# A change to a kernel

A Trainium2 kernel in Tile. Each change is traced through the code before it is run; then its result is given, and at the end why.

## The inputs

From the reference program:

~~~python
D_MODEL = 1024
BATCH = 1
SEQ = 1024
DEPTH = 1
A_WIDTH = D_MODEL // 2
A_HEAD = 64
A_HEADS = A_WIDTH // A_HEAD
A_DECAY_RANK = 64
A_ICLR_RANK = 64
A_GATE_RANK = 128
GN_EPS = 64e-5
B_WIDTH = D_MODEL // 2
B_BLOCKS = 8
B_BLOCK = B_WIDTH // B_BLOCKS
CONV_WIDTH = 4
LRU_C = 8.0
IN_COLS = 3 * A_WIDTH + 2 * B_WIDTH + 2 * D_MODEL
N_GROUPS = 4
EXPERTS_PER_GROUP = 8
N_EXPERTS = N_GROUPS * EXPERTS_PER_GROUP
TOP_K = 2
D_EXPERT = 256
EPS = 1e-6
kernel_name = 'hybrid_rwkv7_rglru_hmoe_adaln'
~~~

## The kernel

This version passes the check below. Parts that the changes do not touch are left out, as marked.

~~~python
import math
from contextlib import ExitStack
import numpy as np
import concourse.bass as bass
import concourse.tile as tile
from concourse import mybir
F32 = mybir.dt.float32
F32R = mybir.dt.float32r
BF = mybir.dt.bfloat16
I32 = mybir.dt.int32
AF = mybir.ActivationFunctionType
OP = mybir.AluOpType
AX = mybir.AxisListType
PSUM = bass.MemoryType.PSUM
DRAM = bass.MemoryType.DRAM
NRAW = 8
C0 = math.exp(-0.5)
EPS = 1e-6
# ... lines 19 to 25 stand in the diff
    VOFF[_n] = (_o, _w)
    _o += _w
NV = _o
def layout(inp):
    f = {k: np.asarray(v) for k, v in inp.items()}
    cols = lambda v: np.ascontiguousarray(v.reshape(-1, 128).T)
    mu = f["mu_rkv"][0]
    parts = {
        "mu_r": cols(mu[:512]), "mu_k": cols(mu[512:1024]), "mu_v": cols(mu[1024:]),
        "mu_wag": cols(f["mu_wag"][0].reshape(-1)),
        "w0": cols(f["w0"][0]), "a0": cols(f["a0"][0]), "k_k": cols(f["k_k"][0]),
        "k_a": cols(f["k_a"][0]), "r_k": cols(f["r_k"][0].reshape(-1)),
# ... lines 38 to 45 stand in the diff
    out = {}
    out["vec"] = np.concatenate([parts[n] for n, _ in VEC], axis=1)
# ... lines 48 to 55 stand in the diff
    out["wl2"] = np.concatenate([f["w2"][0], f["a2"][0]], axis=0)
    out["g2"] = f["g2"][0]
    wg = np.stack([f["w_rgate"][0], f["w_igate"][0]])
# ... lines 59 to 65 stand in the diff
    w13 = np.concatenate([f["w1e"][0].reshape(32, 8, 128, 256), f["w3e"][0].reshape(32, 8, 128, 256)], axis=3)
    w13 = w13.transpose(0, 2, 1, 3).reshape(32, 128, 4096)
    w2e = f["w2e"][0].reshape(32, 2, 128, 1024).transpose(0, 2, 1, 3).reshape(32, 128, 2048)
    out["we"] = np.concatenate([w13, w2e], axis=2)
    return {k: np.ascontiguousarray(v) for k, v in out.items()}
class Stop(Exception):
    pass
def build(tc, A, out, dump=None, stop=None):
    with ExitStack() as top:
        try:
            _build(tc, A, out, dump or {}, stop, top)
        except Stop:
            pass
def _build(tc, A, out, dump, stop, top):
    nc = tc.nc
    V, S, T, P, Y = nc.vector, nc.scalar, nc.tensor, nc.gpsimd, nc.sync
    def dmp(name, ap, idx=slice(None)):
        if name in dump:
            Y.dma_start(dump[name][idx], ap)
    def pool(name, bufs, space=None, side=None):
        kw = {} if space is None else dict(space=space)
        if side is not None:
            kw["side"] = side
        return tc.tile_pool(name=name, bufs=bufs, reuse_waits="tile", **kw)
    const = top.enter_context(pool("const", 1))
    front = top.enter_context(ExitStack())
    wpool = front.enter_context(pool("wpool", 2))
    psum = front.enter_context(pool("psum", 1, PSUM))
    dram = top.enter_context(tc.tile_pool(name="dram", bufs=2, space=DRAM))
    vec = const.tile([128, NV], F32, name="vec")
    Y.dma_start(vec, A["vec"])
    def col(name, i):
        o, w = VOFF[name]
        return vec[:, o + i:o + i + 1]
    def cols(name):
        o, w = VOFF[name]
        return vec[:, o:o + w]
    rel = const.tile([128, 128], F32, name="rel")
    P.iota(rel, pattern=[[1, 128]], base=0, channel_multiplier=-1, allow_small_or_imprecise_dtypes=True)
    ident = const.tile([128, 128], F32, name="ident")
    V.tensor_scalar(ident, rel, 0.0, None, op0=OP.is_equal)
# ... lines 107 to 136 left out
    P.iota(xinit, pattern=[[-4, 8], [1, 32]], base=0, channel_multiplier=0,
           allow_small_or_imprecise_dtypes=True)
    V.tensor_scalar(xinit, xinit, qcol, 0.0, op0=OP.subtract, op1=OP.is_equal)
    epsc = const.tile([128, 4], F32, name="epsc")
    V.memset(epsc[:, 0:1], EPS)
    V.memset(epsc[:, 1:2], 1.0)
    V.memset(epsc[:, 2:3], -1.0)
# ... lines 144 to 148 left out
        V.tensor_scalar(yi, x.bitcast(I32), 1, None, op0=OP.arith_shift_right)
# ... lines 150 to 155 left out
    der = const.tile([128, 80], F32, name="der")
    dcol = {}
    dn = [0]
    def derive(name, n):
        dcol[name] = der[:, dn[0]:dn[0] + n]
        dn[0] += n
        return dcol[name]
    V.tensor_scalar(derive("om_rkv", 12), vec[:, VOFF["mu_r"][0]:VOFF["mu_r"][0] + 12], -1.0, 1.0,
                    op0=OP.mult, op1=OP.add)
    V.tensor_scalar(derive("om_wag", 24), cols("mu_wag"), -1.0, 1.0, op0=OP.mult, op1=OP.add)
    V.tensor_scalar(derive("w0h", 4), cols("w0"), 0.5, None, op0=OP.mult)
    V.tensor_scalar(derive("a0h", 4), cols("a0"), 0.5, None, op0=OP.mult)
    V.tensor_scalar(derive("nkk", 4), cols("k_k"), -1.0, None, op0=OP.mult)
    V.tensor_scalar(derive("kkh", 4), cols("k_k"), 0.5, None, op0=OP.mult)
    V.tensor_scalar(derive("brh", 4), cols("b_r"), 0.5, None, op0=OP.mult)
    V.tensor_scalar(derive("bih", 4), cols("b_i"), 0.5, None, op0=OP.mult)
    V.tensor_scalar(derive("kah", 4), cols("k_a"), 0.5, None, op0=OP.mult)
    V.tensor_scalar(derive("kam", 4), cols("k_a"), -0.5, 1.0, op0=OP.mult, op1=OP.add)
    hpool = front.enter_context(pool("hpool", 1))
    hh = [hpool.tile([128, 1024], F32R, name=f"hh{k}") for k in range(8)]
    hl = [hpool.tile([128, 1024], F32R, name=f"hl{k}") for k in range(8)]
    def split_w(raw, pl, bufs=2):
        n = raw.shape[1]
        h = pl.tile([128, 512], F32R, name="wh", bufs=bufs)
        l = pl.tile([128, 512], F32R, name="wl", bufs=bufs)
# ... lines 181 to 214 stand in the diff
        S.activation(sq, xT[:, k], AF.Square)
        for hf in range(2):
            T.matmul(ssp[hf], ones, sq[:, hf * 512:hf * 512 + 512], start=(k == 0), stop=(k == 7))
    rstd = p0.tile([128, 1024], F32, name="rstd")
    for hf in range(2):
# ... lines 220 to 243 stand in the diff
        V.tensor_scalar(xT[:, k], xT[:, k], G1[:, k:k + 1], modc[:, 0, k:k + 1], op0=OP.mult, op1=OP.add)
        S.copy(hh[k], xT[:, k])
        V.tensor_sub(hl[k], xT[:, k], hh[k].bitcast(F32))
        dmp("h", xT[:, k], (slice(None), k))
    def proj(chunks, hf, ps):
        n = 8
        for k in range(n):
            wh, wl = chunks[k // 4]
            o = (k % 4) * 128
            sl = slice(hf * 512, hf * 512 + 512)
            T.matmul(ps, wh[:, o:o + 128], hh[k][:, sl], start=(k == 0), stop=False)
            T.matmul(ps, wh[:, o:o + 128], hl[k][:, sl], start=False, stop=False)
            T.matmul(ps, wl[:, o:o + 128], hh[k][:, sl], start=False, stop=(k == n - 1))
    def load_block(src, pl=wpool, nr=2, nb=2):
        ch = []
        for i in range(2):
            raw = pl.tile([128, 512], F32, name="wr", bufs=nr)
            Y.dma_start(raw, src[:, i * 512:i * 512 + 512])
            ch.append(split_w(raw, pl, nb))
        return ch
    def pj():
        return psum.tile([128, 512], F32, name="pj", bufs=1)
    banks = iter(("pj", "pg", "aq0", "aq1", "tp", "u1", "u2", "st"))
# ... lines 267 to 272 left out
    for k in range(8):
        for b in range(2):
            for n in range(2):
                wh, wl = lw[b, n, k // 4]
                o = (k % 4) * 128
                for hf in range(2):
                    ps, sl = lps[b, n, hf], slice(hf * 512, hf * 512 + 512)
                    T.matmul(ps, wh[:, o:o + 128], hh[k][:, sl], start=(k == 0), stop=False)
                    T.matmul(ps, wh[:, o:o + 128], hl[k][:, sl], start=False, stop=False)
                    T.matmul(ps, wl[:, o:o + 128], hh[k][:, sl], start=False, stop=(k == 7))
    p0s.close()
    gp = front.enter_context(pool("gp", 2))
    wfil = front.enter_context(pool("wfil", 2))
# ... lines 286 to 297 left out
    for b, dst in ((0, twa), (1, sg)):
        for hf in range(2):
# ... lines 300 to 304 left out
    S.activation(sg, sg, AF.Tanh, scale=0.5)
    V.tensor_scalar(sg, sg, 0.5, 0.5, op0=OP.mult, op1=OP.add)
# ... lines 307 to 310 left out
    yad = dram.tile([4, 128, 1024], F32, name="yad", bufs=1)
# ... lines 312 to 318 left out
    def rkv_block(blk, mu_name, p, om):
        mu = col(mu_name, p)
        dst = full.tile([128, 1024], F32, name=mu_name[-1] + "s", bufs=2 if mu_name == "mu_v" else 1)
        ch = load_block(A["win"][blk])
        cc = None
        for hf in range(2):
# ... lines 325 to 334 left out
    def inv_bcast(pss, eps):
# ... lines 336 to 339 left out
        for j in range(4):
            for h in range(2):
                T.matmul(pin[64 * h:64 * h + 64, j], inv[:, 2 * j + h:2 * j + h + 1].to_broadcast([128, 64]),
                         ident, start=True, stop=True)
# ... lines 344 to 356 left out
    def rwkv_prepare(pd, hf):
        p, wl2, ks, rs, vs = (pd[n] for n in ("p", "wl2", "ks", "rs", "vs"))
        tsl = slice(hf * 512, hf * 512 + 512)
        ps = pj()
# ... lines 361 to 368 left out
        S.activation(EP, u, AF.Exp, scale=-C0)
        S.activation(u, u, AF.Exp, scale=C0)
# ... lines 371 to 373 left out
        ps = pj()
        T.matmul(ps, wl2[64:128], twa[64:128, tsl], start=True, stop=True)
        tha = tmp.tile([128, 512], F32, name="tha")
        S.activation(tha, ps, AF.Tanh, scale=0.5, bias=dcol["a0h"][:, p:p + 1])
# ... lines 378 to 393 left out
        S.activation(tha, tha, AF.Identity, scale=dcol["kah"][:, p:p + 1], bias=dcol["kam"][:, p:p + 1])
# ... lines 395 to 403 left out
        pab = [psum.tile([128, 512], F32, name=f"aq{h}") for h in range(2)]
        for J in range(4):
            for h in range(2):
                hs = slice(64 * h, 64 * h + 64)
# ... lines 408 to 423 left out
        X = unit.tile([128, 8, 32], F32, name="X")
# ... lines 425 to 440 left out
    def unit_pre(q, J):
        hf, d2, AR, BT, KT, BH, KH, XB = (q[n] for n in ("hf", "d2", "AR", "BT", "KT", "BH", "KH", "XB"))
# ... lines 443 to 445 left out
        for h in range(2):
            hs = slice(64 * h, 64 * h + 64)
# ... lines 448 to 458 left out
        ptp = psum.tile([128, 4, 128], F32, name="tp")
# ... lines 460 to 497 left out
    def unit_steps(q, J, pre):
# ... lines 499 to 503 left out
        bank = psum.tile([128, 512], F32, name="st")
        pst = bank[:, 0:256].rearrange("p (c v) -> p c v", c=4)
        py = bank[:, 256:384]
# ... lines 507 to 513 left out
        for c in range(4):
            for h in range(2):
                hs = slice(64 * h, 64 * h + 64)
                T.matmul(pst[hs, c], Ms[hs, c], St[hs], start=False, stop=True, skip_group_check=True)
# ... lines 518 to 523 left out
            for h in range(2):
                hs = slice(64 * h, 64 * h + 64)
                T.matmul(py[hs, 32 * c:32 * c + 32], St[hs], RQ[hs, 32 * c:32 * c + 32], start=False, stop=True,
                         skip_group_check=True)
            St = Sn
        S.copy(q["yt"][:, J * 128:J * 128 + 128], py)
        pd["St"] = St
    def rwkv_finish(q):
        pd, hf, rk, yt = (q[n] for n in ("pd", "hf", "rk", "yt"))
        p, vs, g2 = pd["p"], pd["vs"], pd["g2"]
        tsl = slice(hf * 512, hf * 512 + 512)
        dmp("wkv", yt, (p, slice(None), tsl))
        yo = tmp.tile([128, 512], F32, name="u")
        S.activation(yo, yt, AF.Square)
# ... lines 538 to 541 left out
        V.scalar_tensor_tensor(yt, yt, col("lnx_g", p), pin.rearrange("p j t -> p (j t)"), op0=OP.mult, op1=OP.mult)
        pb = psum.tile([128, 512], F32, name="u1")
        T.matmul(pb, bo, rk, start=True, stop=True)
        V.tensor_mul(rk, pb, vs[:, tsl])
        V.scalar_tensor_tensor(yo, yt, col("lnx_b", p), rk, op0=OP.add, op1=OP.add)
        pg = psum.tile([128, 512], F32, name="u2")
        T.matmul(pg, g2, sg[:, tsl], start=True, stop=True)
        V.tensor_mul(yo, yo, pg)
        Y.dma_start(yad[p][:, tsl], yo)
        dmp("y_a", yo, (p, slice(None), tsl))
    gd = dram.tile([16, 128, 1024], F32, name="gd", bufs=1)
    gch = {}
    def gate_half(n, bank="pg"):
        g, hf = divmod(n, 2)
        if hf == 0:
# ... lines 557 to 593 stand in the diff
            fn(a)
            n -= 1
    def flush(n):
        while len(pend) > n:
            q, J, pre = pend.pop(0)
            unit_steps(q, J, pre)
            if J == 3:
                rwkv_finish(q)
# ... lines 602 to 608 left out
    prepare(0)
    for i in range(8):
        prepare(i + 1)
        for J in range(4):
            pend.append((Q[i], J, unit_pre(Q[i], J)))
            filler(-(-len(fill) // (32 - 4 * i - J)))
            flush(1)
# ... lines 616 to 621 stand in the diff
    Y.dma_start(wr, A["wr"])
    br = back.tile([128, 36], F32, name="br")
    Y.dma_start(br, A["br"][None, :].to_broadcast([128, 36]))
    MODS = ("gt1", "sh2", "sc2", "gt2")
# ... lines 626 to 632 stand in the diff
    yas = ExitStack()
    yap = yas.enter_context(pool("yap", 1, side="right"))
# ... lines 635 to 738 stand in the diff
    def pj3():
        return psum.tile([128, 512], F32, name="pj", bufs=4)
    rp = top.enter_context(pool("rp", 1))
    mg = p3.enter_context(pool("mg", 1))
    mh = [mg.tile([128, 1024], F32R, name=f"mh{d}") for d in range(8)]
# ... lines 744 to 789 stand in the diff
    lg, le = LG[:, :, 0:4], LG[:, :, 4:36].rearrange("p j (g e) -> p j g e", g=4)
    sm = rp.tile([128, 6, 8], F32, name="sm")
    OH = rp.tile([128, 2, 8, 4, 8], F32, name="OH")
    OHf = OH.rearrange("p a j g e -> p a j (g e)")
    Mb = rp.tile([128, 8, 32], BF, name="Mb")
    wts = rp.tile([128, 2, 8], F32, name="wts")
    ramp = rp.tile([128, 8], F32, name="ramp")
    P.iota(ramp, pattern=[[-1, 8]], base=8, channel_multiplier=0, allow_small_or_imprecise_dtypes=True)
    def choose(pl, j0, j1):
        nj = j1 - j0
        J = slice(j0, j1)
        f = lambda shape, name: pl.tile([128, nj] + shape, F32, name=f"{name}{nj}", bufs=1)
        def first_max(src, n, mx, oh, scr):
            V.tensor_reduce(mx, src, axis=AX.X, op=OP.max)
            V.tensor_tensor(scr, src, mx[:, :, None].to_broadcast([128, nj, n]), op=OP.is_equal)
            V.tensor_mul(scr, scr, ramp[:, None, 0:n].to_broadcast([128, nj, n]))
            V.tensor_reduce(sm[:, 5, J], scr, axis=AX.X, op=OP.max)
            V.tensor_tensor(oh, scr, sm[:, 5, J][:, :, None].to_broadcast([128, nj, n]), op=OP.is_equal)
# ... lines 808 to 811 left out
        ogb = og[:, :, :, None].to_broadcast([128, nj, 4, 8])
        V.tensor_mul(big, le[:, J], ogb)
        V.tensor_sub(s4, lg[:, J], sm[:, 0, J][:, :, None].to_broadcast([128, nj, 4]))
        S.activation(s4, s4, AF.Exp)
        V.tensor_reduce(ls, big.rearrange("p j g e -> p j e g"), axis=AX.X, op=OP.add)
# ... lines 817 to 819 left out
        for a, o in ((0, o1), (1, o2)):
            V.tensor_mul(OH[:, a, J], o[:, :, None, :].to_broadcast([128, nj, 4, 8]), ogb)
        V.tensor_add(Mb[:, J], OHf[:, 0, J], OHf[:, 1, J])
        V.tensor_reduce(sm[:, 1, J], s4, axis=AX.X, op=OP.add)
        V.tensor_sub(sm[:, 4, J], sm[:, 3, J], sm[:, 2, J])
        S.activation(sm[:, 4, J], sm[:, 4, J], AF.Exp)
        V.scalar_tensor_tensor(sm[:, 1, J], sm[:, 4, J], 1.0, sm[:, 1, J], op0=OP.add, op1=OP.mult)
        V.reciprocal(wts[:, 0, J], sm[:, 1, J])
        V.tensor_mul(wts[:, 1, J], wts[:, 0, J], sm[:, 4, J])
    def inv_rms(pl, s2, tag):
# ... lines 830 to 832 left out
        S.activation(q, s, AF.Sqrt, scale=1.0 / 1024, bias=epsc[:, 0:1])
# ... lines 834 to 837 left out
        V.scalar_tensor_tensor(y, t, 1.5, y, op0=OP.add, op1=OP.mult)
        return y
    with pool("xt", 1) as xt:
# ... lines 841 to 849 left out
        x1 = back.tile([128, 8, 1024], F32, name="x1")
        for t in range(8):
            Y.dma_start(x1[:, t], A["x"][t * 128:t * 128 + 128, :])
        for hf in range(2):
            sl = slice(hf * 512, hf * 512 + 512)
            for t in range(8):
# ... lines 856 to 872 left out
                pl = psum.tile([36, 128], F32, name="pl")
                for i in range(2):
# ... lines 875 to 877 left out
                    pt = psum.tile([128, 4, 128], F32, name="pt", bufs=2)
# ... lines 879 to 904 left out
    NT = NT0 + NX
# ... lines 906 to 908 left out
    with pool("psumr", 1, PSUM) as psum, pool("ro", 1, side="right") as ro:
# ... lines 910 to 917 left out
        lo = iota([128, 2], "lo", [[1, 2]], 1, 2)
        hi = iota([128, 8], "hi", [[256, 8]], 0, 0)
# ... lines 920 to 922 left out
        V.tensor_scalar(tri, rel, 0.0, None, op0=OP.is_gt)
# ... lines 924 to 947 left out
        T.matmul(pr, tri, Mb, start=True, stop=False, skip_group_check=True)
# ... lines 949 to 959 left out
        V.tensor_scalar(cmp, krow[E, 0], c(0), None, op0=OP.is_gt)
        V.tensor_reduce(c(1), cmp, axis=AX.X, op=OP.add)
        ohp = f([32, 32], "ohp")
        V.tensor_scalar(ohp, iot[E, 0:32], c(1), None, op0=OP.is_equal)
        rows = psum.tile([128, 4, 32], F32, name="rows")
        T.matmul(rows[:, 3], ecol[E].to_broadcast([32, 128]), ohp, start=True, stop=True)
        V.tensor_copy(ordi[:, 0:32], rows[:, 3])
        V.tensor_scalar(c(2), c(1), float(NB), None, op0=OP.is_lt)
        V.tensor_scalar(c(3), c(1), float(NB + N1), None, op0=OP.is_lt)
        V.tensor_scalar(c(4), c(1), float(NB), float(NF), op0=OP.min, op1=OP.add)
# ... lines 970 to 973 left out
        V.tensor_scalar(c(6), c(5), 0.5, 128.0, op0=OP.max, op1=OP.mult)
        c128 = f([32, 8], "c128")
        V.tensor_scalar(c128, mul[E], ncol, None, op0=OP.is_lt)
        V.tensor_reduce(c(7), c128, axis=AX.X, op=OP.add)
        V.tensor_sub(c(7), c(7), c(5))
        V.tensor_tensor(c(8), ncol, c(6), op=OP.is_gt)
# ... lines 980 to 997 left out
        V.tensor_reduce(rk, ov, axis=AX.X, op=OP.add)
# ... lines 999 to 1011 left out
        V.tensor_reduce(rk, ov, axis=AX.X, op=OP.add)
# ... lines 1013 to 1015 left out
        bt = lambda ap: ap.to_broadcast([128, 2, 8, NT])
# ... lines 1017 to 1019 left out
        pi = psum.tile([128, NT], F32, name="pi")
# ... lines 1021 to 1027 left out
        V.tensor_scalar(li, pi, 0.0, 4096.0, op0=OP.is_equal, op1=OP.mult)
        V.scalar_tensor_tensor(sidx, pi, -1.0, li, op0=OP.add, op1=OP.add)
        V.tensor_scalar(gidx, sidx, 1, None, op0=OP.arith_shift_right)
# ... lines 1031 to 1048 left out
    with pool("psume", 1, PSUM) as psum, pool("ew", 1) as ew, pool("ex", 2) as ex:
# ... lines 1050 to 1053 left out
        def expert(src, tiles):
            W = []
            for c in range(3):
                raw = ew.tile([128, 2048], F32, name="w", bufs=NRAW)
                Y.dma_start(raw, src[:, c * 2048:c * 2048 + 2048])
                h = ew.tile([128, 2048], F32R, name="wh", bufs=3)
                l = ew.tile([128, 2048], F32R, name="wl", bufs=3)
                for i in range(2):
                    sl = slice(i * 1024, i * 1024 + 1024)
# ... lines 1063 to 1065 left out
            for ti, m in tiles:
# ... lines 1067 to 1074 left out
                for i in range(2):
                    pt = psum.tile([128, 4, 128], F32, name="pt", bufs=3)
                    for k in range(4):
                        T.transpose(pt[:, k, R], xg[R, (4 * i + k) * 128:(4 * i + k) * 128 + 128], ident[R, R])
                    sl = slice(4 * i, 4 * i + 4)
# ... lines 1080 to 1091 left out
                pt = psum.tile([128, 4, 128], F32, name="pt", bufs=3)
# ... lines 1093 to 1096 left out
                S.copy(eh[:, :, R], pt[:, 0:2, R])
                V.tensor_sub(el[:, :, R], pt[:, 0:2, R], eh[:, :, R].bitcast(F32))
                yt = ex.tile([128, 1024], F32, name="yt")
                h, l = W[2]
                for hf in range(2):
                    sl = slice(hf * 512, hf * 512 + 512)
                    py_ = psum.tile([128, 512], F32, name="py", bufs=3)
# ... lines 1104 to 1108 left out
                    V.tensor_mul(yt[R, sl], py_[R], mrow["gt2"][R, sl])
                P.indirect_dma_start(out=yd, out_offset=bass.IndirectOffsetOnAxis(ap=sidx[R, ti:ti + 1], axis=0),
                                     in_=yt[R], in_offset=None, bounds_check=2047, oob_is_err=False)
        def chosen(i, tiles):
            r = nc.values_load(ordi[0:1, i:i + 1], engines=(mybir.EngineType.SP,), min_val=0, max_val=31)
            expert(A["we"][bass.ds(r, 1)].rearrange("e p n -> p (e n)"), tiles)
# ... lines 1115 to 1117 left out
        for e in range(NF):
            expert(A["we"][e], [(e, 128)])
# ... lines 1120 to 1123 left out
        for p in range(NB, NB + N1):
            order.append(p)
# ... lines 1126 to 1128 left out
        cnt = nc.values_load(ordi[0:1, 32 + NX:33 + NX], min_val=0, max_val=NX)
        def nest(o):
            if o < NX:
                with tc.If(cnt > o):
                    chosen(32 + o, [(NT0 + o, 128)])
                    nest(o + 1)
        nest(0)
    with pool("fin", 3) as fin, pool("fc", 1) as fc:
# ... lines 1137 to 1143 stand in the diff
        dmp("m_shf", shf)
        dmp("m_scf", scf)
        for t in range(8):
            xa = x1[:, t]
            yy = fin.tile([128, 2, 1024], F32, name="yy")
            Y.dma_start(yy.rearrange("p a d -> p (a d)"),
                        yd[t * 256:t * 256 + 256, :].rearrange("(p a) d -> p (a d)", a=2))
            ss = fin.tile([128, 2], F32, name="ssf")
            for hf in range(2):
                sl = slice(hf * 512, hf * 512 + 512)
                for a in range(2):
                    V.scalar_tensor_tensor(xa[:, sl], yy[:, a, sl], wts[:, a, t:t + 1], xa[:, sl], op0=OP.mult,
                                           op1=OP.add)
                S.activation(yy[:, 0, sl], xa[:, sl], AF.Square, accum_out=ss[:, hf:hf + 1])
            dmp("x2", xa, t)
            y = inv_rms(fin, ss, "rf")
            V.scalar_tensor_tensor(xa, xa, y, scf, op0=OP.mult, op1=OP.mult)
            P.tensor_add(xa, xa, shf)
            Y.dma_start(out[t * 128:t * 128 + 128, :], xa)
def kernel(**inputs):
# ... lines 1164 to 1167 left out
    A = {}
    feed = {}
    for n, a in arrays.items():
        feed["in_" + n] = a
        A[n] = nc.dram_tensor("in_" + n, a.shape, mybir.dt.from_np(a.dtype), kind="ExternalInput").ap()
    out = nc.dram_tensor("out_0_dram", (1024, 1024), F32, kind="ExternalOutput").ap()
    with tile.TileContext(nc) as tc:
        build(tc, A, out)
    r = run_bass_kernel_spmd(nc, [feed], core_ids=[0])
    return np.asarray(r.results[0]["out_0_dram"]).reshape(1, 1024, 1024)
~~~

## The check

Each version is built for the chip and then run in the instruction-level simulator with its race detector on. The run must end, and the outputs must be finite and agree with the reference within bounds. A version can fail by a data race, a semaphore race, a deadlock, NaN or inf, wrong values, a read of memory that it has not written, or a refusal by the build. The simulator fills memory that was never written with NaN and refuses most reads of bytes that still belong to an earlier tile. Tile gives a tile its slot at its first write; tiles of one tag take their slots in the order in which the code first writes them, while other ready work may be reordered; a deadlock over slots is found when the kernel is built. The race detector takes semaphore waits and drains, with what follows from them, as order. Queue order serves between TensorE's matmuls and transposes, except in the row-tile case below; on another engine it does not order a compute instruction's write after an earlier compute instruction's read, whatever the distance. It also counts as data races, when nothing orders them, two engines on one PSUM bank and 32-partition quadrant, reads included; two matmuls from different row tiles of one tiling mode into one bank and quadrant; and two Pool instructions in which different Q7 cores both read or both write the same 16 partitions, the cores being counted from each operand's start partition. A wait on an engine's compute instruction covers its earlier compute instructions. Most reads of SBUF or PSUM bytes last written under another tensor's name are refused, padding included.

## Change 1, to the kernel above

~~~diff
--- before.py
+++ after.py
@@ -19,7 +19,7 @@
 GN_EPS = 64e-5
 VEC = [("mu_r", 4), ("mu_k", 4), ("mu_v", 4), ("mu_wag", 24), ("w0", 4), ("a0", 4), ("k_k", 4),
        ("k_a", 4), ("r_k", 4), ("lnx_g", 4), ("lnx_b", 4), ("conv_w", 16), ("conv_b", 4),
-       ("b_r", 4), ("b_i", 4), ("lam", 4), ("g_mix", 8), ("b_sh1", 8), ("b_sc1", 8), ("c", 8)]
+       ("b_r", 4), ("b_i", 4), ("lam", 4), ("g_mix", 8), ("b_mod", 64)]
 VOFF = {}
 _o = 0
 for _n, _w in VEC:
@@ -38,8 +38,7 @@
         "lnx_g": cols(f["lnx_g"][0]), "lnx_b": cols(f["lnx_b"][0]),
         "conv_w": cols(f["conv_w"][0].reshape(-1)), "conv_b": cols(f["conv_b"][0]),
         "b_r": cols(f["b_rgate"][0]), "b_i": cols(f["b_igate"][0]), "lam": cols(f["lam"][0]),
-        "g_mix": cols(f["g_mix"][0]), "b_sh1": cols(f["b_ada"][0][:1024]),
-        "b_sc1": cols(f["b_ada"][0][1024:2048]), "c": cols(f["c"][0]),
+        "g_mix": cols(f["g_mix"][0]), "b_mod": cols(np.concatenate([f["b_ada"][0], f["b_ada_f"]])),
     }
     kmaj = lambda w: w.reshape(-1, 128, w.shape[1]).transpose(1, 0, 2)
     blk = lambda w: kmaj(w).reshape(128, w.shape[0] // 128, -1, 128).transpose(2, 0, 1, 3)
@@ -48,8 +47,8 @@
     x = f["x"][0]
     out["x"] = x
     out["xT"] = x.T.reshape(8, 128, 1024).transpose(1, 0, 2)
-    out["w_ada"] = f["w_ada"][0]
-    out["w_ada_f"] = f["w_ada_f"]
+    out["c"] = f["c"]
+    out["wada"] = np.concatenate([f["w_ada"][0].T, f["w_ada_f"].T]).reshape(64, 128, 1024)
     out["win"] = blk(f["w_in"][0]).reshape(36, 128, 1024)
     lora = np.concatenate([f["w1"][0], f["a1"][0], f["g1"][0]], axis=1)
     out["lora"] = blk(lora).reshape(2, 128, 1024)
@@ -59,7 +58,6 @@
     out["wg"] = wg.reshape(2, 4, 128, 64).transpose(2, 0, 1, 3)
     out["pab"] = np.stack([blk(f["p_a"][0]).reshape(8, 128, 512), blk(f["p_b"][0]).reshape(8, 128, 512)])
     out["wout"] = kmaj(f["w_out"][0])
-    out["brow"] = np.concatenate([f["b_ada"][0][2048:], f["b_ada_f"]]).reshape(24, 256)
     out["grow"] = np.stack([f["g_ffn"][0], f["g_final"]])
     out["wr"] = kmaj(np.concatenate([f["w_rg"][0], f["w_re"][0]], axis=1))
     out["br"] = np.concatenate([f["b_rg"][0], f["b_re"][0]])
@@ -181,34 +179,23 @@
         S.copy(h[:, :n], raw)
         V.tensor_sub(l[:, :n], raw, h[:, :n].bitcast(F32))
         return h, l
+    cpool = front.enter_context(pool("cpool", 1))
+    cb = cpool.tile([128, 1024], F32, name="cb")
+    ccol = cpool.tile([128, 64], F32, name="ccol")
+    def cond_col(pl, i, bufs):
+        wa = pl.tile([128, 1024], F32, name="wa", bufs=bufs)
+        Y.dma_start(wa, A["wada"][i])
+        V.scalar_tensor_tensor(wa, wa, 1.0, cb, op0=OP.mult, op1=OP.mult, accum_out=ccol[:, i:i + 1])
     p0s = front.enter_context(ExitStack())
     p0 = p0s.enter_context(pool("p0", 1))
     xT = p0.tile([128, 8, 1024], F32, name="xT")
+    crow = p0.tile([128, 1024], F32, name="crow")
+    Y.dma_start(crow, A["c"].to_broadcast([128, 1024]))
     for k in range(8):
         Y.dma_start(xT[:, k], A["xT"][:, k])
-    lw = {}
-    for b in range(2):
-        for i in range(2):
-            raw = p0.tile([128, 512], F32, name="lraw", bufs=2)
-            Y.dma_start(raw, A["lora"][b, :, i * 512:i * 512 + 512])
-            for n, base in ((0, dcol["om_wag"]), (1, cols("mu_wag"))):
-                t = p0.tile([128, 512], F32, name="lmix", bufs=2)
-                for kk in range(4):
-                    k = i * 4 + kk
-                    for (lo, hi, j) in (((0, 64, 0), (64, 128, 1)) if b == 0 else ((0, 128, 2),)):
-                        V.tensor_scalar(t[:, kk * 128 + lo:kk * 128 + hi], raw[:, kk * 128 + lo:kk * 128 + hi],
-                                        base[:, j * 8 + k:j * 8 + k + 1], None, op0=OP.mult)
-                lwh = p0.tile([128, 512], F32R, name=f"lwh{b}{i}{n}")
-                lwl = p0.tile([128, 512], F32R, name=f"lwl{b}{i}{n}")
-                S.copy(lwh, t)
-                V.tensor_sub(lwl, t, lwh.bitcast(F32))
-                lw[b, n, i] = (lwh, lwl)
-    cs = p0.tile([128, 8], F32, name="cs")
-    S.activation(cs, cols("c"), AF.Tanh, scale=0.5)
-    V.tensor_scalar(cs, cs, 0.5, 0.5, op0=OP.mult, op1=OP.add)
-    V.tensor_mul(cs, cs, cols("c"))
-    crep = const.tile([128, 8, 32], F32, name="crep")
-    V.tensor_copy(crep, cs[:, :, None].to_broadcast([128, 8, 32]))
+    S.activation(cb, crow, AF.Tanh, scale=0.5)
+    V.tensor_scalar(cb, cb, 0.5, 0.5, op0=OP.mult, op1=OP.add)
+    V.tensor_mul(cb, cb, crow)
     ssp = [psum.tile([128, 512], F32, name=n_, bufs=1) for n_ in ("pj", "pg")]
     for k in range(8):
         sq = p0.tile([128, 1024], F32, name="sq", bufs=2)
@@ -220,24 +207,28 @@
         S.activation(rstd[:, hf * 512:hf * 512 + 512], ssp[hf], AF.Sqrt, scale=1.0 / 1024,
                      bias=epsc[:, 0:1])
     V.reciprocal(rstd, rstd)
+    lw = {}
+    for b in range(2):
+        for i in range(2):
+            raw = p0.tile([128, 512], F32, name="lraw", bufs=2)
+            Y.dma_start(raw, A["lora"][b, :, i * 512:i * 512 + 512])
+            for n, base in ((0, dcol["om_wag"]), (1, cols("mu_wag"))):
+                t = p0.tile([128, 512], F32, name="lmix", bufs=2)
+                for (lo, hi, j) in (((0, 64, 0), (64, 128, 1)) if b == 0 else ((0, 128, 2),)):
+                    kc = lambda ap: ap.rearrange("p (k c) -> p k c", k=4)[:, :, lo:hi]
+                    P.tensor_mul(kc(t), kc(raw), base[:, j * 8 + 4 * i:j * 8 + 4 * i + 4, None]
+                                 .to_broadcast([128, 4, hi - lo]))
+                lwh = p0.tile([128, 512], F32R, name=f"lwh{b}{i}{n}")
+                lwl = p0.tile([128, 512], F32R, name=f"lwl{b}{i}{n}")
+                S.copy(lwh, t)
+                V.tensor_sub(lwl, t, lwh.bitcast(F32))
+                lw[b, n, i] = (lwh, lwl)
     for k in range(8):
-        V.tensor_mul(xT[:, k], xT[:, k], rstd)
-    pm = psum.tile([128, 512], F32, name="aq0")
-    for k in range(8):
-        wa = p0.tile([128, 2048], F32, name="wa", bufs=3)
-        Y.dma_start(wa, A["w_ada"][k * 128:k * 128 + 128, 0:2048])
-        for q in range(4):
-            T.matmul(pm[32 * q:32 * q + 32, :], crep[:, k, :], wa[:, q * 512:q * 512 + 512],
-                     start=(k == 0), stop=(k == 7))
-    rows = p0.tile([128, 512], F32, name="rows")
-    S.copy(rows, pm)
-    pt = psum.tile([128, 4, 128], F32, name="tp")
-    for j in range(4):
-        T.transpose(pt[:, j], rows[:, 128 * j:128 * j + 128], ident)
+        P.tensor_mul(xT[:, k], xT[:, k], rstd)
+    for i in range(16):
+        cond_col(p0, i, 4)
     modc = const.tile([128, 2, 8], F32, name="modc")
-    V.tensor_add(modc.rearrange("p a (q j) -> p (a q) j", j=4),
-                 pt[:, :, 0:128:32].rearrange("p j q -> p q j"),
-                 vec[:, VOFF["b_sh1"][0]:VOFF["b_sh1"][0] + 16].rearrange("p (q j) -> p q j", j=4))
+    V.tensor_add(modc.rearrange("p a k -> p (a k)"), ccol[:, 0:16], cols("b_mod")[:, 0:16])
     G1 = const.tile([128, 8], F32, name="G1")
     V.scalar_tensor_tensor(G1, modc[:, 1], 1.0, cols("g_mix"), op0=OP.add, op1=OP.mult)
     for k in range(8):
@@ -557,37 +548,50 @@
             gch[g] = load_block(A["win"][20 + g], wfil, 1)
         ps = psum.tile([128, 512], F32, name=bank)
         proj(gch[g], hf, ps)
-        gt = gp.tile([128, 512], F32, name="gt", bufs=1)
+        gt = gp.tile([128, 512], F32, name="gt")
         S.activation(gt, ps, AF.Tanh, scale=0.5)
         Y.dma_start(gd[g][:, hf * 512:hf * 512 + 512], gt)
-    md = dram.tile([24, 256], F32, name="md", bufs=1)
-    brow = gp.tile([24, 256], F32, name="brow", bufs=1)
-    Y.dma_start(brow, A["brow"])
-    def cond_rows(c):
-        wa = gp.tile([128, 8, 256], F32, name="wa", bufs=1)
-        w, o = (A["w_ada"], 2048 + c * 256) if c < 16 else (A["w_ada_f"], (c - 16) * 256)
-        Y.dma_start(wa, w[:, o:o + 256].rearrange("(k p) n -> p k n", p=128))
-        pm = psum.tile([128, 64], F32, name="pg")
-        for k in range(8):
-            for q in range(4):
-                T.matmul(pm[32 * q:32 * q + 32, :], crep[:, k, :], wa[:, k, q * 64:q * 64 + 64],
-                         start=(k == 0), stop=False)
-        for q in range(4):
-            T.matmul(pm[32 * q:32 * q + 32, :], ident[0:24, c:c + 1].to_broadcast([24, 32]),
-                     brow[:, q * 64:q * 64 + 64], start=False, stop=True)
-        bt = gp.tile([128, 64], F32, name="bt")
-        S.copy(bt, pm)
-        Y.dma_start(md[c].rearrange("(q n) -> q n", q=4), bt[0:128:32])
+    GK = math.sqrt(2.0 / math.pi)
+    xcd = dram.tile([4, 128, 1024], F32, name="xcd", bufs=1)
+    ggd = dram.tile([4, 128, 1024], F32, name="ggd", bufs=1)
+    cr = gp.tile([128, 4, 4], F32, name="cr", bufs=1)
+    def lru_half(n):
+        b, kind, hf = n // 4, n // 2 % 2, n % 2
+        if hf == 0:
+            gch["b"] = load_block(A["win"][12 + 4 * kind + b], wfil, 1)
+        ps = psum.tile([128, 512], F32, name="pg")
+        proj(gch["b"], hf, ps)
+        t = gp.tile([128, 512], F32, name="gt")
+        if kind == 0:
+            cw = lambda j: col("conv_w", j * 4 + b)
+            S.activation(t, ps, AF.Identity, scale=cw(3), bias=col("conv_b", b))
+            for s_ in range(1, 4):
+                V.scalar_tensor_tensor(t[:, s_:512], ps[:, 0:512 - s_], cw(3 - s_), t[:, s_:512],
+                                       op0=OP.mult, op1=OP.add)
+            if hf == 0:
+                V.tensor_copy(cr[:, b, 0:3], ps[:, 509:512])
+            else:
+                for s_ in range(1, 4):
+                    V.scalar_tensor_tensor(t[:, 0:s_], cr[:, b, 3 - s_:3], cw(3 - s_), t[:, 0:s_],
+                                           op0=OP.mult, op1=OP.add)
+        else:
+            S.activation(t, ps, AF.Square)
+            S.activation(t, t, AF.Identity, scale=0.044715, bias=epsc[:, 1:2])
+            V.tensor_mul(t, t, ps)
+            S.activation(t, t, AF.Tanh, scale=GK)
+            V.scalar_tensor_tensor(t, t, 1.0, ps, op0=OP.add, op1=OP.mult)
+        Y.dma_start((xcd, ggd)[kind][b][:, hf * 512:hf * 512 + 512], t)
     Q = {}
     PD = {}
     pend = []
     fill = []
-    NG = 28
-    for n in range(max(NG, 24)):
-        if n < NG:
-            fill.append((gate_half, n))
-        if n < 24:
-            fill.append((cond_rows, n))
+    NG = 30
+    halves = [(lru_half, n) for n in range(16)] + [(gate_half, n) for n in range(NG)]
+    fill = []
+    for n in range(48):
+        if n < len(halves):
+            fill.append(halves[n])
+        fill.append((lambda i: cond_col(gp, i, 1), 16 + n))
     def filler(n):
         while n and fill:
             fn, a = fill.pop(0)
@@ -616,6 +620,13 @@
     flush(0)
     if stop == "rwkv":
         raise Stop
+    md = dram.tile([48, 128], F32, name="md", bufs=1)
+    V.tensor_add(ccol[:, 16:64], ccol[:, 16:64], cols("b_mod")[:, 16:64])
+    pm = psum.tile([48, 128], F32, name="tp")
+    T.transpose(pm, ccol[:, 16:64], ident)
+    mrows = gp.tile([48, 128], F32, name="mrows", bufs=1)
+    S.copy(mrows, pm)
+    Y.dma_start(md, mrows)
     rw.close()
     back = top.enter_context(pool("back", 1, side="right"))
     wr = back.tile([128, 8, 36], F32, name="wr_")
@@ -626,7 +637,7 @@
     mrow = {}
     LG = back.tile([128, 8, 36], F32, name="LG")
     def load_row(dst, i):
-        Y.dma_start(dst, md[4 * i:4 * i + 4].rearrange("(o a) b -> o (a b)", o=1).to_broadcast([128, 1024]))
+        Y.dma_start(dst, md[8 * i:8 * i + 8].rearrange("(o a) b -> o (a b)", o=1).to_broadcast([128, 1024]))
     ybs = back.tile([128, 8, 1024], F32R, name="x1")
     yh = [None] * 4 + [ybs[:, k] for k in range(4)]
     yl = [None] * 4 + [ybs[:, 4 + k] for k in range(4)]
@@ -635,104 +646,8 @@
     for k in range(4):
         yh[k] = yap.tile([128, 1024], F32R, name=f"yh{k}")
         yl[k] = yap.tile([128, 1024], F32R, name=f"yl{k}")
-    with ExitStack() as gs_:
-        gl = gs_.enter_context(pool("gl", 1))
-        for k in range(4):
-            for hf in range(2):
-                sl = slice(hf * 512, hf * 512 + 512)
-                raw = gl.tile([128, 512], F32, name="wr", bufs=2)
-                Y.dma_start(raw, yad[k][:, sl])
-                S.copy(yh[k][:, sl], raw)
-                P.tensor_sub(yl[k][:, sl], raw, yh[k][:, sl].bitcast(F32))
-        wbds = [gl.tile([128, 2, 128], F32, name=f"wbd{i}") for i in range(2)]
-        for t in wbds:
-            P.memset(t, 0.0)
-        sp = gl.tile([128, 6, 4], F32, name="sp")
-        lam = cols("lam")
-        V.tensor_scalar(sp[:, 0], lam, -1.0, None, op0=OP.mult)
-        V.tensor_tensor(sp[:, 1], sp[:, 0], lam, op=OP.max)
-        S.activation(sp[:, 1], sp[:, 1], AF.Exp, scale=-1.0)
-        V.tensor_scalar(sp[:, 2], sp[:, 1], 2.0, None, op0=OP.add)
-        V.reciprocal(sp[:, 2], sp[:, 2])
-        V.tensor_mul(sp[:, 2], sp[:, 2], sp[:, 1])
-        V.tensor_mul(sp[:, 3], sp[:, 2], sp[:, 2])
-        V.memset(sp[:, 4], 1.0 / 19)
-        for i in range(8, -1, -1):
-            V.tensor_mul(sp[:, 4], sp[:, 4], sp[:, 3])
-            V.tensor_scalar(sp[:, 4], sp[:, 4], 1.0 / (2 * i + 1), None, op0=OP.add)
-        V.tensor_mul(sp[:, 4], sp[:, 4], sp[:, 2])
-        V.tensor_scalar(sp[:, 0], sp[:, 0], 0.0, None, op0=OP.max)
-        V.scalar_tensor_tensor(sp[:, 5], sp[:, 4], 2.0, sp[:, 0], op0=OP.mult, op1=OP.add)
-        V.tensor_scalar(sp[:, 5], sp[:, 5], 2.0, None, op0=OP.mult)
-        GK = math.sqrt(2.0 / math.pi)
-        for b in range(4):
-            cw = lambda j: col("conv_w", j * 4 + b)
-            wbd = wbds[b % 2]
-            Y.dma_start(wbd[0:64, :, 0:64], A["wg"][0:64, :, b])
-            Y.dma_start(wbd[64:128, :, 64:128], A["wg"][64:128, :, b])
-            cr = gl.tile([128, 4], F32, name="cr", bufs=2)
-            half = lambda name, bufs=2: gl.tile([128, 512], F32, name=name, bufs=bufs)
-            ch = load_block(A["win"][12 + b])
-            X = []
-            for hf in range(2):
-                ps = psum.tile([128, 512], F32, name=f"aq{hf}")
-                proj(ch, hf, ps)
-                xc = half("xc")
-                S.activation(xc, ps, AF.Identity, scale=cw(3), bias=col("conv_b", b))
-                for s_ in range(1, 4):
-                    V.scalar_tensor_tensor(xc[:, s_:512], ps[:, 0:512 - s_], cw(3 - s_), xc[:, s_:512],
-                                           op0=OP.mult, op1=OP.add)
-                if hf == 0:
-                    V.tensor_copy(cr[:, 0:3], ps[:, 509:512])
-                else:
-                    for s_ in range(1, 4):
-                        V.scalar_tensor_tensor(xc[:, 0:s_], cr[:, 3 - s_:3], cw(3 - s_), xc[:, 0:s_],
-                                               op0=OP.mult, op1=OP.add)
-                dmp("xc", xc, (b, slice(None), slice(hf * 512, hf * 512 + 512)))
-                X.append(xc)
-            ch = load_block(A["win"][16 + b])
-            G = []
-            for hf in range(2):
-                ps = psum.tile([128, 512], F32, name=("pj", "tp")[hf], bufs=1)
-                proj(ch, hf, ps)
-                gg = half("gg")
-                q2 = half("q2", 1)
-                S.activation(q2, ps, AF.Square)
-                S.activation(q2, q2, AF.Identity, scale=0.044715, bias=epsc[:, 1:2])
-                V.tensor_mul(q2, q2, ps)
-                S.activation(q2, q2, AF.Tanh, scale=GK)
-                V.scalar_tensor_tensor(gg, q2, 1.0, ps, op0=OP.add, op1=OP.mult)
-                G.append(gg)
-            prev = None
-            for hf in range(2):
-                sl = slice(hf * 512, hf * 512 + 512)
-                xc, gg = X[hf], G[hf]
-                gr, gi = half("gr"), half("gi")
-                for i, (dst, bias) in enumerate(((gr, "brh"), (gi, "bih"))):
-                    pg = psum.tile([128, 512], F32, name=f"u{i + 1}")
-                    T.matmul(pg, wbd[:, i], xc, start=True, stop=True)
-                    S.activation(dst, pg, AF.Tanh, scale=0.5, bias=dcol[bias][:, b:b + 1])
-                S.activation(gr, gr, AF.Tanh, scale=sp[:, 5, b:b + 1], bias=sp[:, 5, b:b + 1])
-                rc = half("rc")
-                S.activation(rc, gr, AF.Identity, bias=epsc[:, 1:2])
-                V.reciprocal(rc, rc)
-                S.activation(gr, gr, AF.Sqrt)
-                P.tensor_mul(gr, gr, rc)
-                V.scalar_tensor_tensor(gi, gi, 1.0, xc, op0=OP.add, op1=OP.mult)
-                V.tensor_mul(gr, gr, gi)
-                S.activation(rc, rc, AF.Identity, scale=2.0, bias=epsc[:, 2:3])
-                hs_ = half("hs")
-                V.tensor_tensor_scan(hs_, rc, gr, prev[:, 511:512] if hf else 0.0, op0=OP.mult, op1=OP.add)
-                prev = hs_
-                dmp("lru", hs_, (b, slice(None), sl))
-                V.scalar_tensor_tensor(gg, hs_, 0.5, gg, op0=OP.mult, op1=OP.mult)
-                dmp("y_b", gg, (b, slice(None), sl))
-                S.copy(yh[4 + b][:, sl], gg)
-                P.tensor_sub(yl[4 + b][:, sl], gg, yh[4 + b][:, sl].bitcast(F32))
-        for n in range(NG, 32):
-            gate_half(n, ("pg", "st")[n % 2])
-    if stop == "lru":
-        raise Stop
+    for n in range(NG, 32):
+        gate_half(n, ("pg", "st")[n % 2])
     front.close()
     p3 = top.enter_context(ExitStack())
     psum = p3.enter_context(pool("psum3", 1, PSUM))
@@ -744,46 +659,113 @@
     mpt = {(d, hf): mg.tile([128, 512], F32, name=f"ml{d}{hf}") for d in range(8) for hf in range(2)}
     ml = {}
     wos = ExitStack()
-    with pool("wp2", 2) as wpool, pool("mt", 2) as mt:
-        for i in range(2):
-            for d in range(8):
-                raw = wpool.tile([128, 512], F32, name="wr", bufs=2)
-                Y.dma_start(raw, A["pab"][i, d])
-                wh, wl = split_w(raw, wpool)
-                for hf in range(2):
-                    sl = slice(hf * 512, hf * 512 + 512)
-                    ps = pj3()
-                    for k in range(4):
-                        o = k * 128
-                        T.matmul(ps, wh[:, o:o + 128], yh[4 * i + k][:, sl], start=(k == 0), stop=False)
-                        T.matmul(ps, wh[:, o:o + 128], yl[4 * i + k][:, sl], start=False, stop=False)
-                        T.matmul(ps, wl[:, o:o + 128], yh[4 * i + k][:, sl], start=False, stop=(k == 3))
-                    g = mt.tile([128, 512], F32, name="g", bufs=4)
-                    Y.dma_start(g, gd[8 * i + d][:, sl])
-                    if i == 0:
-                        V.scalar_tensor_tensor(mpt[d, hf], g, 1.0, ps, op0=OP.add, op1=OP.mult)
-                    else:
-                        V.scalar_tensor_tensor(g, g, 1.0, ps, op0=OP.add, op1=OP.mult)
-                        P.tensor_add(g, g, mpt[d, hf])
-                        S.activation(mh[d][:, sl], g, AF.Copy, scale=0.5)
-                        ml[d, hf] = mg.tile([128, 512], F32R, name=f"ml{d}{hf}")
-                        V.scalar_tensor_tensor(ml[d, hf], g, 0.5, mh[d][:, sl].bitcast(F32), op0=OP.mult,
-                                               op1=OP.subtract)
-                        dmp("merged", g, (d, slice(None), sl))
-                if i == 1:
-                    for kk in (2 * d, 2 * d + 1):
-                        hf, k = divmod(kk, 8)
-                        raw = wo.tile([128, 512], F32, name="wr", bufs=2)
-                        Y.dma_start(raw, A["wout"][:, k, hf * 512:hf * 512 + 512])
-                        h = wo.tile([128, 512], F32R, name=f"oh{k}{hf}")
-                        l = wo.tile([128, 512], F32R, name=f"ol{k}{hf}")
-                        S.copy(h, raw)
-                        V.tensor_sub(l, raw, h.bitcast(F32))
-                        oh_[k, hf], ol_[k, hf] = h, l
+    m2 = ExitStack()
+    wpool, mt = m2.enter_context(pool("wp2", 2)), m2.enter_context(pool("mt", 2))
+    gs_ = ExitStack()
+    gl = gs_.enter_context(pool("gl", 1))
+    half = lambda name, bufs=2: gl.tile([128, 512], F32, name=name, bufs=bufs)
+    for hf in range(2):
+        for k in range(4):
+            sl = slice(hf * 512, hf * 512 + 512)
+            raw = half("wr")
+            Y.dma_start(raw, yad[k][:, sl])
+            S.copy(yh[k][:, sl], raw)
+            V.tensor_sub(yl[k][:, sl], raw, yh[k][:, sl].bitcast(F32))
+    wbd = gl.tile([128, 4, 2, 128], F32, name="wbd")
+    P.memset(wbd, 0.0)
+    Y.dma_start(wbd[0:64, :, :, 0:64], A["wg"][0:64].rearrange("p i b n -> p b i n"))
+    Y.dma_start(wbd[64:128, :, :, 64:128], A["wg"][64:128].rearrange("p i b n -> p b i n"))
+    sp = gl.tile([128, 6, 4], F32, name="sp")
+    lam = cols("lam")
+    V.tensor_scalar(sp[:, 0], lam, -1.0, None, op0=OP.mult)
+    V.tensor_tensor(sp[:, 1], sp[:, 0], lam, op=OP.max)
+    S.activation(sp[:, 1], sp[:, 1], AF.Exp, scale=-1.0)
+    V.tensor_scalar(sp[:, 2], sp[:, 1], 2.0, None, op0=OP.add)
+    V.reciprocal(sp[:, 2], sp[:, 2])
+    V.tensor_mul(sp[:, 2], sp[:, 2], sp[:, 1])
+    V.tensor_mul(sp[:, 3], sp[:, 2], sp[:, 2])
+    V.memset(sp[:, 4], 1.0 / 19)
+    for i in range(8, -1, -1):
+        V.tensor_mul(sp[:, 4], sp[:, 4], sp[:, 3])
+        V.tensor_scalar(sp[:, 4], sp[:, 4], 1.0 / (2 * i + 1), None, op0=OP.add)
+    V.tensor_mul(sp[:, 4], sp[:, 4], sp[:, 2])
+    V.tensor_scalar(sp[:, 0], sp[:, 0], 0.0, None, op0=OP.max)
+    V.scalar_tensor_tensor(sp[:, 5], sp[:, 4], 2.0, sp[:, 0], op0=OP.mult, op1=OP.add)
+    V.tensor_scalar(sp[:, 5], sp[:, 5], 2.0, None, op0=OP.mult)
+    prev = {}
+    def lru(b, hf):
+        sl = slice(hf * 512, hf * 512 + 512)
+        xc, gg = half("xc"), half("gg")
+        Y.dma_start(xc, xcd[b][:, sl])
+        Y.dma_start(gg, ggd[b][:, sl])
+        dmp("xc", xc, (b, slice(None), sl))
+        gr, gi = half("gr"), half("gi")
+        for i, (dst, bias) in enumerate(((gr, "brh"), (gi, "bih"))):
+            pg = psum.tile([128, 512], F32, name="pt", bufs=2)
+            T.matmul(pg, wbd[:, b, i], xc, start=True, stop=True)
+            S.activation(dst, pg, AF.Tanh, scale=0.5, bias=dcol[bias][:, b:b + 1])
+        S.activation(gr, gr, AF.Tanh, scale=sp[:, 5, b:b + 1], bias=sp[:, 5, b:b + 1])
+        rc = half("rc")
+        S.activation(rc, gr, AF.Identity, bias=epsc[:, 1:2])
+        V.reciprocal(rc, rc)
+        S.activation(gr, gr, AF.Sqrt)
+        P.tensor_mul(gr, gr, rc)
+        V.scalar_tensor_tensor(gi, gi, 1.0, xc, op0=OP.add, op1=OP.mult)
+        V.tensor_mul(gr, gr, gi)
+        S.activation(rc, rc, AF.Identity, scale=2.0, bias=epsc[:, 2:3])
+        hs_ = half("hs")
+        V.tensor_tensor_scan(hs_, rc, gr, prev[b][:, 511:512] if hf else 0.0, op0=OP.mult, op1=OP.add)
+        prev[b] = hs_
+        dmp("lru", hs_, (b, slice(None), sl))
+        V.scalar_tensor_tensor(gg, hs_, 0.5, gg, op0=OP.mult, op1=OP.mult)
+        dmp("y_b", gg, (b, slice(None), sl))
+        S.copy(yh[4 + b][:, sl], gg)
+        P.tensor_sub(yl[4 + b][:, sl], gg, yh[4 + b][:, sl].bitcast(F32))
+    def merge(i, d):
+        raw = wpool.tile([128, 512], F32, name="wr", bufs=2)
+        Y.dma_start(raw, A["pab"][i, d])
+        wh, wl = split_w(raw, wpool)
+        for hf in range(2):
+            sl = slice(hf * 512, hf * 512 + 512)
+            ps = pj3()
+            for k in range(4):
+                o = k * 128
+                T.matmul(ps, wh[:, o:o + 128], yh[4 * i + k][:, sl], start=(k == 0), stop=False)
+                T.matmul(ps, wh[:, o:o + 128], yl[4 * i + k][:, sl], start=False, stop=False)
+                T.matmul(ps, wl[:, o:o + 128], yh[4 * i + k][:, sl], start=False, stop=(k == 3))
+            g = mt.tile([128, 512], F32, name="g", bufs=4)
+            Y.dma_start(g, gd[8 * i + d][:, sl])
             if i == 0:
-                yas.close()
-                wo = wos.enter_context(pool("wo", 1, side="right"))
-                oh_, ol_ = {}, {}
+                V.scalar_tensor_tensor(mpt[d, hf], g, 1.0, ps, op0=OP.add, op1=OP.mult)
+            else:
+                V.scalar_tensor_tensor(g, g, 1.0, ps, op0=OP.add, op1=OP.mult)
+                P.tensor_add(g, g, mpt[d, hf])
+                S.activation(mh[d][:, sl], g, AF.Copy, scale=0.5)
+                ml[d, hf] = mg.tile([128, 512], F32R, name=f"ml{d}{hf}")
+                V.scalar_tensor_tensor(ml[d, hf], g, 0.5, mh[d][:, sl].bitcast(F32), op0=OP.mult,
+                                       op1=OP.subtract)
+                dmp("merged", g, (d, slice(None), sl))
+    for n in range(8):
+        lru(n % 4, n // 4)
+        merge(0, n)
+    gs_.close()
+    yas.close()
+    if stop == "lru":
+        raise Stop
+    wo = wos.enter_context(pool("wo", 1, side="right"))
+    oh_, ol_ = {}, {}
+    for d in range(8):
+        merge(1, d)
+        for kk in (2 * d, 2 * d + 1):
+            hf, k = divmod(kk, 8)
+            raw = wo.tile([128, 512], F32, name="wr", bufs=2)
+            Y.dma_start(raw, A["wout"][:, k, hf * 512:hf * 512 + 512])
+            h = wo.tile([128, 512], F32R, name=f"oh{k}{hf}")
+            l = wo.tile([128, 512], F32R, name=f"ol{k}{hf}")
+            S.copy(h, raw)
+            V.tensor_sub(l, raw, h.bitcast(F32))
+            oh_[k, hf], ol_[k, hf] = h, l
+    m2.close()
     if stop == "merged":
         raise Stop
     h2d = dram.tile([1024, 1024], F32, name="h2d", bufs=1)
@@ -1137,7 +1119,7 @@
         fr = [fc.tile([128, 1024], F32, name=f"fr{i}") for i in range(2)]
         gf = fc.tile([128, 1024], F32, name="gf")
         for i in range(2):
-            Y.dma_start(fr[i], md[16 + 4 * i:20 + 4 * i].rearrange("(o a) b -> o (a b)", o=1).to_broadcast([128, 1024]))
+            Y.dma_start(fr[i], md[32 + 8 * i:40 + 8 * i].rearrange("(o a) b -> o (a b)", o=1).to_broadcast([128, 1024]))
         Y.dma_start(gf, A["grow"][1:2].to_broadcast([128, 1024]))
         shf, scf = fr
         V.scalar_tensor_tensor(scf, scf, 1.0, gf, op0=OP.add, op1=OP.mult)
~~~

### Trace

**Step 1. The hunks in order.**
- VEC: drops b_sh1, b_sc1 and c (24 columns) and adds b_mod (64); `vec` grows by 160 bytes a partition.
- layout: `b_mod` columns; `c` and `wada` [64,128,1024] replace `w_ada`, `w_ada_f` and `brow`.
- Front: `cpool` (`cb`, `ccol`), `cond_col`, `crow`; the `lw` loop moves after `rstd` and multiplies on Pool; the crep matmuls go.
- Fillers: `gt` gets two slots; `lru_half` writes `xcd` and `ggd` through bank `pg`; `cond_rows` becomes `cond_col`; NG is 30.
- After flush: `md` [48,128] from a transpose of `ccol[:, 16:64]` in bank `tp`.
- load_row: eight md rows a vector.
- The old gl block is removed except the last gate halves.
- Merge: `gl` under psum3, `lru(b, hf)` alternating with `merge(0, d)`, then `wo` and `merge(1, d)`.
- Final: md rows 32:40 and 40:48.

**Step 2. Indices of the modulation vectors.** Is every row where its reader looks? `w_ada[0].T` gives 6144 rows, or 48 chunks, and `w_ada_f.T` gives 16, so `reshape(64, 128, 1024)` fits. Chunks 0 to 15 are sh1 and sc1, written by `for i in range(16)` and read as `ccol[:, 0:16]`. The filler uses `16 + n`, n = 0..47, covering 16, ..., 63. Chunk 16+r lands in md row r, so gt1 is rows 0:8, gt2 rows 24:32, and the final pair 32:40 and 40:48. `b_mod` concatenates in the same sequence. The indices agree.

**Step 3. Front operands.** `cb` is silu(c) over the free axis on every partition: `crow` comes by broadcast DMA, then tanh, the affine step and the multiply. `cond_col` multiplies `wa` by `cb` with `accum_out=ccol[:, i:i + 1]`, a row dot product in fp32 and SBUF. The transpose reads [128,48] and writes `pm` [48,128]. All 48 columns have been written if the fill list is empty: the divisor `32 - 4 * i - J` is 1 at i = 7, J = 3, so the last call takes everything left. No read there is unwritten.

The Pool multiplies `kc(t), kc(raw)` and `P.tensor_mul(xT[:, k], xT[:, k], rstd)` touch SBUF only, which GpSimd can reach. For b = 0 the two column ranges 0:64 and 64:128 fill `lmix`; for b = 1 the range 0:128 does. The multiplier column j*8 + 4*i + kk matches the removed `j * 8 + k`.

**Step 4. lru_half.** n = 0: b 0, kind 0, hf 0, loads win[12]. n = 1 uses the same chunks and reads `cr[:, 0]`, written by n = 0. n = 2: kind 1, win[16]. n = 15: b 3, kind 1, hf 1, win[19]. For s_ = 1 the fix-up reads cr column 2, which is ps 511; for s_ = 3 it reads columns 0:3. The arithmetic is that of the removed block. Each VectorE instruction has at most one PSUM input, within the PSUM page's rule. Tile supplies the waits between ScalarE and VectorE on bank `pg`, and both halves of `xcd` and `ggd` are written before the merge phase reads them.

**Step 5. Space.** In the filler phase the change is gt +2048, wa -4096, brow -1024, bt -512, cr +64, mrows +512, cpool +4352, crep -1024, vec +160: +480 bytes. That is small, and the full total cannot be formed. In p0, wa falls from 24 to 16 KiB, rows goes and crow comes, so it shrinks.

In the merge phase gl holds wr, wbd and six half tags at 4096 bytes each, 32,768 plus sp; yap holds 32,768. Together that is about 65,700 bytes, below the 69,632 of `wo` (wr 4096 and 32 tiles of 2048), which stands beside the same mg, wp2 and mt afterwards as before. No new peak appears there. The printed psum3 tags pj (4), pt (2) and pl (1) make 7 banks, and the new `pt` tile has the printed `pt` shape's 2 KiB.

**Step 6. yap and the merge.** Does `merge(0, n)` read y_b early? It reads `yh[4 * 0 + k]`, k = 0..3, from yad only. `merge(1, d)` reads yh[4..7] and comes after all eight lru calls in the code. `ml` and `mpt` share a tag with one slot: `P.tensor_add(g, g, mpt[d, hf])` is mpt's last reader and comes before ml's write. That chain can proceed.

**Step 7. Slots of the tiles in lru.** `half = lambda name, bufs=2`, so xc, gg, gr, gi, rc and hs have two slots each. The first five are used within one call only. `hs_` is different: `prev[b] = hs_` keeps it for a later call. Is that later call near enough?

The calls are `lru(n % 4, n // 4)`:
- n = 0: (b 0, hf 0), scan writes hs#0 in slot 0, prev[0] = hs#0.
- n = 1: (1, 0), hs#1 takes slot 1, prev[1] = hs#1.
- n = 2: (2, 0), hs#2 needs a third slot.
- n = 3: (3, 0), hs#3.
- n = 4: (0, 1), scan writes hs#4 and reads `prev[b][:, 511:512] if hf else 0.0`, which is hs#0.
- n = 7: (3, 1) reads hs#3.

Slot 0 comes free for hs#2 only when every access to hs#0 is done, and the scan of n = 4 is one of them. That scan's output is hs#4, of the same tag, first written after hs#2 and hs#3. So hs#2 waits for hs#0's release, the release waits for the scan of n = 4, and that scan waits behind hs#2. Slot 1 is no way out: hs#1 is read by the scan of n = 5, which writes hs#5.

In the removed code hf was the inner loop, so hs for hf 1 followed hs for hf 0 of the same b directly, and two slots were enough. With hf outermost four values are live across b, and at n = 4 a fifth is written. Reordering other ready work cannot break the cycle, since tiles of one tag keep code order.

**Step 8. Remaining places.** `wbd` is cleared by Pool and then filled by two DMAs on disjoint partition halves, with Tile ordering the overlapping writes. The final `gate_half` calls, n = 30 and 31, use `pg` and `st`; n = 30 is even and loads chunk 15 first. `yas` closes before `wo` opens on the right side. Nothing here stops the build earlier on the printed lines.

**Step 9. Weighing.** The only fault found is the cycle over the two `hs` slots. It holds on every schedule and is met while the kernel is built, before any value is computed. The unformed space total of the filler phase, at +480 bytes, is a weak rival. The forecast is a deadlock over slots at `hs_ = half("hs")` of the third lru call.

Verdict before the run: it deadlocks (chance of passing: 3 in 100).

### Result

The version deadlocked.

~~~text
DeadlockException: Deadlock detected!
Tile x1_8985 (needed by I-8986, InstDMACopy from kernel.py::834) is waiting for a slot of tag 'x1' (without tag= or offset=, a tile's tag is its name) of pool 'back' (bufs=1); all of that tag's slots are held by x1_7787.
Tile gg_8239 (needed by I-8241, InstDMACopy from kernel.py::700) is waiting for a slot of tag 'gg' (without tag= or offset=, a tile's tag is its name) of pool 'gl' (bufs=2); all of that tag's slots are held by gg_8111, gg_8175.
Tile hs_8131 (needed by I-8132, InstTensorScalarPtr from kernel.py::717) is waiting for a slot of tag 'hs' (without tag= or offset=, a tile's tag is its name) of pool 'gl' (bufs=2); all of that tag's slots are held by hs_8003, hs_8067.
Tile gr_8242 (needed by I-8246, InstActivation from kernel.py::706) is waiting for a slot of tag 'gr' (without tag= or offset=, a tile's tag is its name) of pool 'gl' (bufs=2); all of that tag's slots are held by gr_8114, gr_8178.
Tile xc_8430 (needed by I-8432, InstDMACopy from kernel.py::699) is waiting for a slot of tag 'xc' (without tag= or offset=, a tile's tag is its name) of pool 'gl' (bufs=2); all of that tag's slots are held by xc_8302, xc_8366.
Tile pt_8311 (needed by I-8312, InstMatmult from kernel.py::705) is waiting for a slot of tag 'pt' (without tag= or offset=, a tile's tag is its name) of pool 'psum3' (bufs=2); all of that tag's slots are held by pt_8244, pt_8308.
Tile wh_8617 (needed by I-8619, InstTensorCopy from kernel.py::179) is waiting for a slot of tag 'wh' (without tag= or offset=, a tile's tag is its name) of pool 'wp2' (bufs=2); all of that tag's slots are held by wh_8501, wh_8559.
Tile g_8634 (needed by I-8635, InstDMACopy from kernel.py::737) is waiting for a slot of tag 'g' (without tag= or offset=, a tile's tag is its name) of pool 'mt' (bufs=4); all of that tag's slots are held by g_8518, g_8538, g_8576, g_8596.
[cut]
~~~

## Trying a fix

Step 7 found this cycle. hs_8131 is the third call's tile; hs_8003 and hs_8067, in both slots of tag 'hs' in pool 'gl', await the scans of calls five and six. The x1, gg, gr, xc, pt, wh and g waits follow; the message is cut. The carries need their own storage, one column per b.

~~~diff
--- before.py
+++ after.py
@@ -693,5 +693,5 @@
     V.scalar_tensor_tensor(sp[:, 5], sp[:, 4], 2.0, sp[:, 0], op0=OP.mult, op1=OP.add)
     V.tensor_scalar(sp[:, 5], sp[:, 5], 2.0, None, op0=OP.mult)
-    prev = {}
+    hc = gl.tile([128, 4], F32, name="hc")
     def lru(b, hf):
         sl = slice(hf * 512, hf * 512 + 512)
@@ -715,6 +715,7 @@
         S.activation(rc, rc, AF.Identity, scale=2.0, bias=epsc[:, 2:3])
         hs_ = half("hs")
-        V.tensor_tensor_scan(hs_, rc, gr, prev[b][:, 511:512] if hf else 0.0, op0=OP.mult, op1=OP.add)
-        prev[b] = hs_
+        V.tensor_tensor_scan(hs_, rc, gr, hc[:, b:b + 1] if hf else 0.0, op0=OP.mult, op1=OP.add)
+        if hf == 0:
+            V.tensor_copy(hc[:, b:b + 1], hs_[:, 511:512])
         dmp("lru", hs_, (b, slice(None), sl))
         V.scalar_tensor_tensor(gg, hs_, 0.5, gg, op0=OP.mult, op1=OP.mult)
~~~

No hs tile is read after its own call now, so two slots suffice. The scan for hf 1 reads column b of hc, filled four calls earlier with the same fp32 value. Four columns add 16 bytes before padding, against 6144 for five hs slots, so gl and yap stay below the later wo. The remaining risk is a fault that the deadlock hid, such as a race or a wrong value in the moved parts, none of which has run yet. Chance of passing: 84 in 100.

The patched version was refused by the build.

~~~text
ValueError: Unable to balance aps with more than 3 dims for APs wbd_7947 and in_wg with shapes [64, 8, 1, 64] and [64, 4, 2, 64]; aps [[1024, 64], [128, 8], [1, 1], [1, 64]] and [[512, 64], [64, 4], [256, 2], [1, 64]]
  Generated at kernel.py:676
  line 1157, in kernel: with tile.TileContext(nc) as tc:
~~~

### A second try, on top of the first

The slot deadlock is gone; the build now refuses a DMA that it hid. The message sets wbd_7947 against in_wg. On the wbd side p steps 1024; the dims b and i of sizes 4 and 2 step 256 and 128, so they merge into [128, 8] before the 64 elements. On the in_wg side the rearrangement to `p b i n` steps 512, 64 and 256: b by 64 and i by 256 cannot merge. That side needs four dims, and only three are allowed. Change 1 brought this in when it gathered the four loads per partition half into one. A repair has to split b or i off. Splitting b gives slices [64, 2, 64], the shape of the removed loads, in both halves; the second `Y.dma_start` has the same slip.

~~~diff
--- before.py
+++ after.py
@@ -674,6 +674,7 @@
     wbd = gl.tile([128, 4, 2, 128], F32, name="wbd")
     P.memset(wbd, 0.0)
-    Y.dma_start(wbd[0:64, :, :, 0:64], A["wg"][0:64].rearrange("p i b n -> p b i n"))
-    Y.dma_start(wbd[64:128, :, :, 64:128], A["wg"][64:128].rearrange("p i b n -> p b i n"))
+    for b in range(4):
+        Y.dma_start(wbd[0:64, b, :, 0:64], A["wg"][0:64, :, b])
+        Y.dma_start(wbd[64:128, b, :, 64:128], A["wg"][64:128, :, b])
     sp = gl.tile([128, 6, 4], F32, name="sp")
     lam = cols("lam")
~~~

Each of the eight loads has dims 64, 2 and 64: steps 1024, 128 and 1 in wbd, 512, 256 and 1 in in_wg. That is three a side, and the removed block used the same source slices. The blocks are disjoint and follow the memset, so contents and space stay the same. The other new DMAs printed have at most three dims. Races and values are still untested in a run, which is the remaining doubt. Chance of passing: 85 in 100.

The patched version passed the check.

The run confirms both patches together. The first patch alone ended in the refusal above, the second was not tried without the first, and the patched version was not run on a chip. They cure both faults without more order than needed: `hc` carries the column that the later scan reads, and each load has three dims a side. Given up are the single `wbd` load per partition half, now four, and 16 bytes before padding for `hc`, plus four small copies. The second try said that a repair has to split `b` or `i` off, which is too strict. With `wbd` laid out as [128, 2, 4, 128] and read as `wbd[:, i, b]`, gate and block would merge on both sides, and one load per partition half would need three dims; that form was not run.

## Why change 1 failed

The rule that decides the first fault stands with the check: tiles of one tag are first written in code order, so a tile's first write cannot wait for a reader that itself must wait for that write, here because the reader is the first write of a later tile of the tag. Before the change, the inner `for hf in range(2):` under each `b` put the two halves next to each other, and two slots with `prev` were enough.

The second fault has its rule in the build's own message: the two sides of a DMA must balance in at most three dims. Before the change, `A["wg"][0:64, :, b]` took one `b` at a time, so each load had partition, gate and column only. The deadlock hid this refusal, since the build stopped on slots first.

On a chip. The build stops while the instructions are being ordered, so no program exists and nothing reaches a chip.

The trace in hindsight. The forecast was right for the run of change 1, and step 7 decided it. Recounted: +480 bytes in the filler phase, 65,632 against 69,632 bytes in the merge phase, seven PSUM banks of printed tags. The trace did not count the dims of the two rearranged `wbd` loads. Step 8 looked at them only for order and overlap, and step 9 found the slot cycle alone, so the second fault showed only once the cycle was gone. The values of steps 2 to 4 were not run with change 1 alone. The patched version keeps the lines of those steps and every pool and tile size but for the added `hc`, 16 bytes before padding, so its pass bears them out and answers the space question of step 5. Step 5's filler total rested on left-out lines, as it said.

To carry over. When a loop over blocks and halves is reordered so that the half becomes the outer index, count how many tiles of each tag stay live until their later reader, and compare that with the tag's `bufs`; a carried tile such as `prev[b]` needs its reader before the next writes run out of slots. When several loads are gathered into one, count the dims that each side needs: two dims that merge on one side need not merge on the other.
